# A change to a kernel

A Trainium2 kernel in raw Bass. Each change is traced through the code before it is run; then its result is given, and at the end why.

## The inputs

From the reference program:

~~~python
D_MODEL = 1024
BATCH = 1
SEQ = 512
DEPTH = 1
MEM_LEN = 256
MIX_WIDTH = D_MODEL
HGRN_WIDTH = MIX_WIDTH // 2
MLSTM_WIDTH = MIX_WIDTH - HGRN_WIDTH
HGRN_HEADS = 4
HGRN_HEAD_DIM = HGRN_WIDTH // HGRN_HEADS
MLSTM_HEADS = 4
MLSTM_HEAD_DIM = MLSTM_WIDTH // MLSTM_HEADS
CONV_WIDTH = 5
XATTN_HEADS = 4
XATTN_HEAD_DIM = D_MODEL // XATTN_HEADS
D_FF = 4 * D_MODEL
CHUNK = 64
NORM_EPS = 1e-6
MLSTM_FGATE_BIAS = 3.0
IN_SPLITS = (HGRN_WIDTH, HGRN_WIDTH, HGRN_WIDTH, HGRN_WIDTH, HGRN_WIDTH,
             MLSTM_WIDTH, MLSTM_WIDTH, MLSTM_WIDTH, MLSTM_WIDTH,
             MLSTM_HEADS, MLSTM_HEADS, MLSTM_HEADS, MLSTM_HEADS)
D_IN = 5 * HGRN_WIDTH + 4 * MLSTM_WIDTH + 4 * MLSTM_HEADS
ATT_HEADS = 8
ATT_KV_HEADS = 2
ATT_HEAD_DIM = 64
ATT_GROUP = ATT_HEADS // ATT_KV_HEADS
ATT_Q_DIM = ATT_HEADS * ATT_HEAD_DIM
ATT_KV_DIM = ATT_KV_HEADS * ATT_HEAD_DIM
WINDOW = 128
ATT_BLOCK = 128
ROPE_DIM = ATT_HEAD_DIM // 4
ROPE_THETA = 500000.0
GLA_HEADS = 4
EPS = 1e-6
def setup_inputs(seed=0):
    out = dict(first_inputs(seed))
    for name, value in second_inputs(seed + 1).items():
        if name != "x":
            out[name + "_2"] = value
    return out
def setup_inputs(seed=0):
    import zlib
    import numpy as np
    out = dict(_drawn_inputs(seed))
    spreads = {}
    factors = {'norm_xattn': 7.923,
     'norm_mem': 4.104,
     'mlstm_conv_b': 5.558,
     'attn_sink_2': 57.519,
     'norm_ple_2': 3.007}
    for name, (base, spread) in spreads.items():
        noise = np.random.default_rng([zlib.crc32(name.encode()), seed]).standard_normal(out[name].shape)
        drawn = base * np.exp(spread * noise) if base else spread * noise
        out[name] = __import__('jax').numpy.asarray(drawn.astype(out[name].dtype))
    for name, factor in factors.items():
        out[name] = (out[name] * factor).astype(out[name].dtype)
    return out
~~~

## The kernel

This version passes the check below. Parts that the changes do not touch are left out, as marked.

~~~python
from contextlib import ExitStack
from itertools import chain
import numpy as np
import concourse.bass as bass
from concourse import mybir
ALU = mybir.AluOpType
ACT = mybir.ActivationFunctionType
F32 = mybir.dt.float32
F32R = mybir.dt.float32r
I32 = mybir.dt.int32
AX = mybir.AxisListType
P = 128
S = 512
D = 1024
ST = S // P
KT = D // P
# ... lines 17 to 35 left out
STAGES = [("norm_mix", KT), ("proj_h", 20), ("gz", 1), ("hgrn", HG_OPS, LEFT), ("proj_m", 16, RIGHT),
# ... lines 37 to 42 left out
          ("proj_v", 8, RIGHT), ("alpha", 8, LEFT), ("gatt", 8, RIGHT), ("yatt", 8), ("gla", GLA_OPS, LEFT),
          ("proj_r", 8 + 8, RIGHT), ("turn_gla", KT, LEFT),
# ... lines 45 to 47 left out
COLUMNS = ((("norm_mix", "norm_mix", 0, 8), ("norm_xattn", "norm_xattn", 0, 8), ("norm_mem", "norm_mem", 0, 8), ("norm_mlp", "norm_mlp", 0, 8),
            ("norm_mix_2", "norm_mix_2", 0, 8), ("norm_ffn_2", "norm_ffn_2", 0, 8), ("norm_ple_2", "norm_ple_2", 0, 8),
            ("b_qf", "b_in", 0, 12), ("b_mqk", "b_in", 2560, 8), ("conv_w", "mlstm_conv_w", 0, 40), ("conv_b", "mlstm_conv_b", 0, 8)),
           (("mix_g", "hgrn_norm", 0, 4), ("mix_g2", "mlstm_norm", 0, 4), ("gla_g", "gla_norm_2", 0, 8),
            ("bias_f", "gla_gate_bias_fwd_2", 0, 4), ("bias_b", "gla_gate_bias_bwd_2", 0, 4)))
BASE, BANK, USE = {}, [], []
_uses = [0] * 8
for _name, _count, *_where in STAGES:
    BASE[_name] = len(BANK)
    _where = _where[0] if _where else tuple(range(8))
    for _i in range(_count):
        BANK.append(_where[_i % len(_where)])
        USE.append(_uses[BANK[-1]])
        _uses[BANK[-1]] += 1
def program(nc, A, out):
    ctx = ExitStack()
    with ctx:
        build(nc, ctx, A, out)
def build(nc, ctx, A, out):
    def sb(name, shape, dt=F32):
        return ctx.enter_context(nc.sbuf_tensor(name, shape, dt))
    x_keep = nc.dram_tensor("x_keep", (S, D), F32, kind="Internal").ap()
    p_keep = nc.dram_tensor("p_keep", (P, 8 * 512), F32, kind="Internal").ap()
    def sem(name):
        return ctx.enter_context(nc.semaphore(name))
    arena_at = -(-nc.sbuf_base // 32) * 32
    arena = sb("arena", [P, ARENA])
    arena_r = nc.alloc_sbuf_tensor_at("arena_r", [P, ARENA], F32R, offset=arena_at)
    X = sb("X", [P, ST, D])
    shared_at = -(-nc.sbuf_base // 32) * 32
    shared = sb("shared", [P, 4 * PANEL])
# ... lines 79 to 81 left out
    ident = sb("ident", [P, P])
    ones = sb("ones", [P, S])
    chunk_mask = sb("chunk_mask", [P, 4 * CW])
    levels_m = sb("levels_m", [P, 2, len(LEVELS), 64])
    tri = sb("tri", [P, 3, P])
# ... lines 87 to 92 stand in the diff
    class Area:
        def __init__(self, at=0, of=None):
            self.at, self.of = at, arena if of is None else of
        def take(self, *dims):
            n = int(np.prod(dims))
            a = self.of[:, self.at:self.at + n]
            self.at += n
            assert self.at <= ARENA, self.at
            if len(dims) == 1:
                return a
            names = "abcdef"[:len(dims)]
            return a.rearrange(f"p ({' '.join(names)}) -> p {' '.join(names)}", **dict(zip(names, dims)))
    bank_full = [sem(f"bank_full{i}") for i in range(8)]
# ... lines 106 to 112 stand in the diff
            sems[name] = sem(name)
        return sems[name]
# ... lines 115 to 120 left out
    def bank_written(eng, n):
        eng.wait_ge(bank_full[BANK[n]], USE[n] + 1)
    def bank_take(eng, n):
        bank_written(eng, n)
# ... lines 125 to 127 left out
    def bank_done(eng, n):
        eng.wait_ge(bank_free[BANK[n]], USE[n] + 1)
    def release_own(eng, ins, n):
        bank_release(ins, n)
        bank_done(eng, n)
    class Chain:
        def __init__(self, eng, name):
            self.eng, self.sem, self.n = eng, sem(name), 0
        def __call__(self, ins):
            self.n += 1
# ... lines 138 to 152 stand in the diff
    part_used = sem("part_used")
    def add(w, c0, n, base, groups=4, k0=0, kt=KT, closes=True, split=True):
        nonlocal own_signals, split_count
        count = min(4, kt)
        kp = kt // count
        first = len(parts)
        for q in range(count):
            last = closes and q == count - 1
            src = w[0, (k0 + q * kp) * P:(k0 + (q + 1) * kp) * P, c0:c0 + n].rearrange("(k p) n -> p k n", p=P)
# ... lines 162 to 165 left out
            parts.append(dict(src=src, kp=kp, n=n, k0=q * kp, split=split_count if split else 0,
                              bank=base + groups - 1 if last else None, signal=own_signals))
        panels.append(dict(parts=range(first, len(parts)), base=base, groups=groups, closes=closes))
    def stage(name, w, cols, base=None, **kw):
        PB[name] = len(panels)
        for i, c0 in enumerate(cols):
            add(w, c0, 512, (BASE[name] if base is None else base) + 4 * i, **kw)
    W1, W2 = A["w_in"], A["w_in_2"]
    stage("proj_h", W1, range(0, 2560, 512))
    stage("proj_m", W1, range(2560, 4608, 512))
    PB["xk"] = len(panels)
    for i in range(2):
        add(A["w_xkv"], 512 * i, 512, BASE["xk%d" % i])
    PB["xv"] = len(panels)
    for i in range(2):
        add(A["w_xkv"], D + 512 * i, 512, BASE["xv"] + 2 * i, groups=MT_)
    stage("out1", A["w_out"], (0, 512))
    stage("xqkv", A["w_xq"], (0, 512))
    stage("xout", A["w_xo"], (0, 512))
    for half in range(2):
        stage("up%d" % half, A["w_up"], range(2048 * half, 2048 * half + 2048, 512))
        PB["down%d" % half] = len(panels)
        for i in range(2):
            for k in range(2):
                add(A["w_down"], i * 512, 512, BASE["down%d" % half] + 4 * i, k0=(2 * half + k) * KT, closes=k == 1)
    PB["proj_a"] = len(panels)
    add(W2, 0, 512, BASE["proj_a"])
    add(W2, 512, 256, BASE["proj_a"] + 4)
    stage("proj_g", W2, (768, 1280))
    stage("proj_v", W2, (1792, 2304))
# ... lines 196 to 203 left out
    late = len(parts)
# ... lines 205 to 210 left out
    def part_done(eng, p):
        if parts[p]["bank"] is not None:
            bank_written(eng, parts[p]["bank"])
        else:
            eng.wait_ge(part_used, parts[p]["signal"])
# ... lines 216 to 220 left out
    COL = {}
    for which in range(2):
        at = 0
        for name, _, _, count in COLUMNS[which]:
# ... lines 225 to 227 left out
        which, c = COL[name]
# ... lines 229 to 232 left out
    sink = small[:, 96:104]
    pos_f = small[:, 104:108]
    sm_a, sm_b, sm_c, sm_d = (small[:, 112 + 16 * i:128 + 16 * i] for i in range(4))
    pos_i = small[:, 180:184].bitcast(I32)
    invf = small[:, 184:192]
# ... lines 238 to 259 left out
    WG = Area(vm_at).take(KT, P)
# ... lines 261 to 286 left out
    def first_act(act):
        act.wait_ge(S_("consts"), 1)
        act.activation(small[:, 19:20], eps_, ACT.Sqrt)
        for j in range(ST + 1):
            if j < ST:
                act.wait_ge(S_("x_in%d" % j), 16)
                act.activation(XS[:, j, :], X[:, j, :], ACT.Square, scale=1.0 / 32.0, accum_out=mean8[:, 0, 0, j:j + 1]).then_inc(S_("first_sq"), 1)
# ... lines 294 to 319 left out
    eight = lambda name: range(BASE[name], BASE[name] + 8)
    def fused_act(act, tag, added, gain, dst, base, whole=False):
# ... lines 322 to 330 left out
        for i in range(2):
            act.activation(half(XS, ST - 1, i), half(X, ST - 1, i), ACT.Copy, scale=inv[:, 0, ST - 1:ST]).then_inc(S_("fused_xa"), 1)
# ... lines 333 to 339 left out
    def fused_dve(dve, link, tag, added, gain, dst, base, whole=False):
# ... lines 341 to 366 left out
    def final_mix_act(act, added):
# ... lines 368 to 379 left out
        for i in range(2):
            act.activation(half(XS, ST - 1, i), half(XS, ST - 1, i), ACT.Copy, scale=inv[:, 1, ST - 1:ST]).then_inc(S_("fused_xa"), 1)
        for d in range(KT):
            evac_hi(act, BASE["norm_mix2"] + d, XTS[:, 0, d, :], par("norm_mix_2", d))
    def final_mix_dve(dve, link, added):
        dve.wait_ge(S_("nf_in"), 16)
        for i in range(2):
            for j in range(ST):
# ... lines 388 to 390 left out
                dve.tensor_tensor(half(XS, j, i), half(X, j, i), bc[:, i * 512:(i + 1) * 512], ALU.mult).then_inc(S_("xg"), 1)
# ... lines 392 to 413 left out
    class Hidden:
        def __init__(self, first):
            self.first = first
    def product(pe, w, x, fm, toks=S, cn=512, ready=None):
        for _ in product_steps(pe, w, x, fm, toks, cn, ready):
            pass
    def product_steps(pe, w, x, fm, toks=S, cn=512, ready=None):
        panel = panels[w]
        for p in panel["parts"]:
# ... lines 423 to 436 left out
            for g in range(panel["groups"]):
# ... lines 438 to 440 left out
                for kk in range(part["kp"]):
                    k = part["k0"] + kk
                    for a, b in pairs:
# ... lines 444 to 446 left out
                        else:
                            j, c0 = g % ST, g // ST * 512
# ... lines 449 to 461 left out
    def split_parts_of(pool, link, name, count=None, skip=0, takes_over=False):
        todo = [p for w in range(PB[name], next_stage(name)) for p in panels[w]["parts"] if parts[p]["split"]]
        if takes_over:
            pool.wait_ge(S_("w_split"), parts[todo[skip]]["split"] - 1)
        for p in todo[skip:None if count is None else skip + count]:
            pool.wait_ge(raw_full[p % 4], 16 * (p // 4 + 1))
            s_ = parts[p]["split"]
            if s_ > 2:
                part_done(pool, split_parts[s_ - 3])
            hi, lo = split_slot(p)
            link(pool.tensor_tensor(hi, raw(p), small[:, 18:19].to_broadcast([P, hi.shape[1]]), ALU.add))
            pool.tensor_tensor(lo, raw(p), hi.bitcast(F32), ALU.subtract).then_inc(S_("w_split"), 1)
            split_turn[0] += 1
# ... lines 475 to 500 left out
        for _ in range(count):
            next(steps, None)
    def gates_product(pe, w, bank, n, count):
        pe.wait_ge(S_("gates_split"), count)
# ... lines 505 to 509 left out
    def evac_hi(act, n, dst, gain=1.0, toks=S):
        bank = bank_take(act, n)
        act.activation(dst, bank[:, 0:toks], ACT.Copy, scale=gain).then_inc(S_("x_hi"), 1)
# ... lines 513 to 606 left out
    def hg_act(act):
        hi, done = [2], [0]
        def keys_of(m):
# ... lines 610 to 612 left out
            act.activation(HK, NLK[:, d, :, c * C:(c + 1) * C], ACT.Exp, scale=-1.0).then_inc(S_("h_k"), 1)
# ... lines 614 to 619 left out
        for m in range(2 * ST):
            d, i, c = chunk_of(m)
            cv = hg_view(CH, d, c)
            for l, b in enumerate(LEVELS):
# ... lines 624 to 628 left out
                act.activation(k, k, ACT.Exp, scale=-1.0 if d == 0 else 1.0).then_inc(S_("h_e"), 1)
# ... lines 630 to 781 left out
        for _ in steps:
# ... lines 783 to 832 left out
    def mix_turn(pe, n0, d0, count=4):
# ... lines 834 to 843 left out
    def conv_silu(act, part):
# ... lines 845 to 849 left out
        act.drain().then_inc(S_("conv"), 4)
    def conv_taps(dve, link, part):
# ... lines 852 to 858 left out
        dve.sem_inc(S_("conv_y"), 4)
# ... lines 860 to 865 left out
    def mix_act(act, link, hi):
# ... lines 867 to 870 left out
        act.dma_start(MEMX, A["mem"].rearrange("a (j p) d -> p (a j) d", p=P)).then_inc(S_("mem_in"), 16)
# ... lines 872 to 893 left out
        act.activation(RE[0:64, :], RE[0:64, :], ACT.Exp, scale=-1.0).then_inc(S_("rows"), 1)
# ... lines 895 to 897 left out
        act.drain().then_inc(S_("cols"), 1)
# ... lines 899 to 909 left out
        act.dma_start(X[:, :, :], A["x"].rearrange("a (j p) d -> p (a j) d", p=P)).then_inc(S_("x_again"), 16)
# ... lines 911 to 951 left out
    def mix_dve(dve, link):
# ... lines 953 to 961 left out
        dve.sem_inc(S_("r_a"), 1)
# ... lines 963 to 982 left out
        dve.sem_inc(S_("mt"), 1)
# ... lines 984 to 1007 left out
        for h in range(H):
# ... lines 1009 to 1012 left out
            for d in range(2):
                dve.sem_inc(bank_free[BANK[spread(h, d)]], 1)
# ... lines 1015 to 1056 left out
    ZW = Area(0).take(KT, P)
    ZWS = Area(KT * P, arena_r).take(2, KT, P)
    ZT = Area(3 * KT * P).take(S)
    UP = Area(3 * KT * P + S).take(S)
# ... lines 1061 to 1073 left out
    SCO = a.take(2, ST, 384)
    PRO = a.take(3, ST, 384)
# ... lines 1076 to 1084 stand in the diff
    cg_at = sco_at + KT * S
    a = Area(cg_at + 2 * H * ST * CW)
    MID, NMID, END = (a.take(2, H, ST) for _ in range(3))
    a = Area(gla_at)
    QE, KE, KF = (a.take(H, C) for _ in range(3))
    QF, AT_, KDT_ = ([a.take(H, C) for _ in range(2)] for _ in range(3))
    GST = a.take(H, 256)
    SQD = [a.take(256) for _ in range(2)] + [levels_m.rearrange("p d l x -> p (d l x)")[:, 256 * i:256 * i + 256] for i in range(2)]
    GR = [bc[:, :].rearrange("p (j x) -> p j x", j=ST), Area(ST * D).take(ST, 512)]
# ... lines 1094 to 1104 left out
    XG = [a.take(KT, P) for _ in range(2)]
    OH = [a.take(ST, 2, CAP) for _ in range(2)]
    AOH = [a.take(2, S) for _ in range(2)]
# ... lines 1108 to 1112 left out
    ring = [a.take(XPANEL) for _ in range(6)]
    ring += [shared[:, i * XPANEL:(i + 1) * XPANEL] for i in (2, 3, 0, 1, 4, 5, 6, 7)]
    assert len(ring) == RING
# ... lines 1116 to 1120 left out
    PS_ = [arena[:, hg_at + 512 * i:hg_at + 512 * i + 512] for i in range(6)] + [bc[:, 512 * i:512 * i + 512] for i in range(2)]
# ... lines 1122 to 1133 left out
    NH = 8
# ... lines 1135 to 1141 left out
    att_bank = {x: BASE["attn"] + i for i, x in enumerate(att_order)}
# ... lines 1143 to 1188 left out
    def attn_act(act):
        done, place = [0], {x: k for k, x in enumerate(att_order)}
        for h in range(NH + 2):
            if h < NH:
# ... lines 1193 to 1199 left out
                act.activation(att_cell(sm_d, h), att_cell(sm_b, h), ACT.Exp, bias=sink[:, h:h + 1]).then_inc(S_("aexp"), 1)
# ... lines 1201 to 1213 left out
    def attn_dve(dve, link):
        dve.memset(SCO[:, :, 0, 0:P], NEG)
        link(dve.memset(SCO[:, :, ST - 1, 2 * P:3 * P], NEG))
        for h in range(NH + 3):
# ... lines 1218 to 1223 left out
            if h < NH:
# ... lines 1225 to 1234 left out
                dve.tensor_scalar(att_cell(sm_b, h), att_cell(sm_a, h), sink[:, h:h + 1], -1.0, ALU.max, ALU.mult).then_inc(S_("amax"), 1)
# ... lines 1236 to 1304 left out
    def gla_act(act, link):
# ... lines 1306 to 1357 left out
        act.drain().then_inc(S_("gr"), 1)
# ... lines 1359 to 1444 left out
    def expert_load(sp, q):
        e, c, w, i = q % 2, q // 2 % 4, q // 8 % 3, q // 24
        src = A[("w_exp_gate_2", "w_exp_up_2", "w_exp_down_2")[w]][0, 2 * i + e, 2 * c * P:(2 * c + 2) * P, :]
        if q >= RING:
            sp.wait_ge(S_("x_used"), (q - RING) // 2 + 1)
        sp.dma_start(ring[q % RING].rearrange("p (k n) -> p k n", k=2), src.rearrange("(k p) n -> p k n", p=P)).then_inc(panels_full[q // 2 % (RING // 2)], 16)
    def expert_product(pe, name, w, i):
        banks_ = [bank_claim(pe, x_bank[name, i, h]) for h in range(2)]
        for c in range(4):
# ... lines 1454 to 1468 left out
            else:
                ins.then_inc(bank_full[BANK[x_bank[name, i, 1]]], 1)
                pe.drain().then_inc(S_("x_used"), 1)
# ... lines 1472 to 1515 left out
    def expert_act(act, i):
        for h in range(2):
# ... lines 1518 to 1521 left out
            act.sem_inc(bank_free[BANK[n]], 1)
# ... lines 1523 to 1530 left out
    def expert_choice(dve, i):
# ... lines 1532 to 1534 left out
        dve.tensor_tensor(OH[i % 2], iota[:, :].unsqueeze(1).unsqueeze(1).to_broadcast(cells),
                          SLOT[:, :, 2 * i:2 * i + 2].unsqueeze(3).to_broadcast(cells), ALU.is_equal).then_inc(S_("oh"), 1)
        dve.wait_ge(S_("oh"), i + 1)
        dve.tensor_tensor(AOH[i % 2][:, 0].rearrange("p (j e c) -> p j e c", j=ST, e=2), OH[i % 2],
                          AFF[:, :, 2 * i:2 * i + 2].unsqueeze(3).to_broadcast(cells), ALU.mult).then_inc(S_("aoh"), 1)
    def expert_gathered(dve, i):
        if i == PAIRS:
            return
        which, c0 = COL["norm_ffn_2"]
        for half in range(2):
            n = x_bank["x", i, half]
            bank = bank_take(dve, n)
            gain = PT[:, which, c0 + 4 * half:c0 + 4 * half + 4].unsqueeze(2).to_broadcast([P, 4, P])
# ... lines 1548 to 1551 left out
    def expert_dve(dve, i):
# ... lines 1553 to 1555 left out
        for h in range(2):
# ... lines 1557 to 1562 left out
            dve.sem_inc(bank_free[BANK[n]], 1)
# ... lines 1564 to 1569 left out
    def ple_evacuate(act, g):
        bank = bank_take(act, ple[g])
# ... lines 1572 to 1578 stand in the diff
        def rest(name, skip=2):
            split_parts_of(pool, link, name, skip=skip)
        def split_gates(w, parts_):
            shape = list(parts_.shape)[2:]
            w = w.rearrange("p (j r) n -> p j (r n)", j=shape[0])
            link(pool.tensor_tensor(parts_[:, 0], w, small[:, 18:19].unsqueeze(2).to_broadcast([P] + shape), ALU.add))
            pool.tensor_tensor(parts_[:, 1], w, parts_[:, 0].bitcast(F32), ALU.subtract).then_inc(S_("gates_split"), 1)
        pool.memset(small[:, :], 0.0).then_inc(S_("zeroed"), 1)
        link(pool.memset(ident[:, :], 0.0))
# ... lines 1588 to 1604 stand in the diff
        pool.memset(tri[:, :, :], 1.0)
        link(pool.memset(band[:, :, :], 0.0))
        split_lo(pool, link, "proj_h", lo_at, 5)
        for i, (bs, st, cmul) in enumerate(((0, 1, -1), (-1, -1, 1), (0, -1, 1))):
# ... lines 1609 to 1617 left out
        for d in range(2):
            for l, b in enumerate(LEVELS):
# ... lines 1620 to 1622 left out
                link(pool.affine_select(out=m, in_=m, compare_op=ALU.is_ge, fill=0.0, base=-lo,
                                        pattern=[[-2 * b, 64 // b], [0, b]], channel_multiplier=1))
# ... lines 1625 to 1631 stand in the diff
        mix_pool(pool, link)
        rest("out1", 0)
        bank_written(pool, cell_out(H - 1, ST - 1))
# ... lines 1635 to 1673 stand in the diff
        n = BASE["gz"]
        gates_product(pe, WGS, bank_claim(pe, n), n, 1)
# ... lines 1676 to 1712 left out
        fused_pe(pe, "n5", BASE["norm_mix2"])
        turned_mix2 = range(BASE["norm_mix2"], BASE["norm_mix2"] + KT)
        product(pe, PB["proj_a"], XB, fm=False, ready=turned_mix2)
# ... lines 1716 to 1722 stand in the diff
        for i in range(6):
            n = BASE["turn_qk"] + i
            bank = bank_claim(pe, n)
            for j in range(ST):
                src = (AQ[:, j, 2 * i:2 * i + 2, :].rearrange("p h x -> p (h x)") if i < 4
# ... lines 1728 to 1736 stand in the diff
            r = slice(32 * (i // 4), 32 * (i // 4) + 16)
            bank = bank_claim(pe, n)
            bank_ready(pe.matmul(bank[:, :], UP[r, (i % 4) * P:(i % 4 + 1) * P], ZT[r, :], start=True, stop=True), n)
            run_steps(steps, 1)
        for _ in steps:
# ... lines 1742 to 1748 stand in the diff
        gla_turn(pe, 0)
        for _ in steps:
            pass
        gla_turn(pe, 1)
        for i in range(2):
            product(pe, PB["ygla"] + i, [GTS[:, b] for b in range(2)], fm=True, ready=eight("turn_gla"))
        product(pe, PB["out2"], XB, fm=False, ready=eight("ygla"))
# ... lines 1756 to 1799 left out
        fused_pe(pe, "n7", BASE["norm_ple"])
        for i in range(2):
# ... lines 1802 to 1812 stand in the diff
            bank_release(act.activation(QH[:, h, :], bank[:, :], ACT.Silu, bias=par("b_qf", h)), n)
        for d in range(2):
# ... lines 1815 to 1821 left out
            link(act.activation(t, t, ACT.Exp, scale=-1.0))
# ... lines 1823 to 1831 left out
        fused_act(act, "n2", eight("out1"), "norm_xattn", XTS, BASE["norm_x"])
# ... lines 1833 to 1836 left out
        def powers(h):
            for i in range(ST * h, ST * h + ST):
                n = BASE["xscore"] + i
                act.wait_ge(S_("xmax"), i + 1)
                bank_release(act.activation(XPA[:, i // ST, i % ST, :], banks[BANK[n]][:, 0:MEM], ACT.Exp, bias=sm_b[:, i:i + 1], scale=256 ** -0.5,
                                            accum_out=sm_c[:, i:i + 1]), n)
        def turned_powers(h):
            for k in range(MT_):
                n = BASE["xturn"] + 2 * h + k
                bank = bank_take(act, n)
                if h >= 2:
                    bank_written(act, BASE["xpv"] + 2 * (h - 2) + 1)
# ... lines 1849 to 1864 left out
        fused_act(act, "n4", eight("xout"), "norm_mlp", XTS, BASE["norm_mlp"])
        for half_ in range(2):
            for f in range(16):
                n = BASE["up%d" % half_] + f
                bank_done(act, n)
# ... lines 1870 to 1890 stand in the diff
                bank_done(act, BASE["alpha"] + 4 * d + i)
            if d:
                act.wait_ge(S_("gt_used"), 1)
            link(act.activation(GT, CG[:, d].rearrange("p h c x -> p (h c) x")[:, :, 1:CW], ACT.Abs))
            link(act.activation(GT, GT, ACT.Exp, scale=-1.0))
            act.activation(GT, GT, ACT.Ln, bias=1.0).then_inc(S_("ln_g"), 1)
        for i in range(8):
# ... lines 1898 to 1905 stand in the diff
            n = BASE["ygla"] + i
            act.wait_ge(S_("y_sum"), i + 1)
            act.activation(XTS[:, 0, i, :], banks[BANK[n]][:, :], ACT.Copy).then_inc(S_("y_hi"), 1)
        act.dma_start(X[:, :, :], x_keep.rearrange("(j p) d -> p j d", p=P)).then_inc(S_("x_back"), 16)
        act.dma_start(PIN[:, :, :], A["p_2"][0].rearrange("a (j p) d -> p (a j) d", p=P)).then_inc(S_("p_in"), 16)
        act.dma_start(WP[:, :, :], A["w_ple_2"][0].rearrange("(k p) n -> p k n", p=P)).then_inc(S_("wp_in"), 16)
        act.dma_start(WR[:, :, :], A["w_router_2"][0].rearrange("(k p) n -> p k n", p=P)).then_inc(S_("wr_in"), 16)
        act.dma_start(bc[:, D:2 * D], A["norm_final_2"].partition_broadcast(P)).then_inc(S_("gain_in"), 16)
# ... lines 1914 to 1924 left out
        act.drain().then_inc(S_("p_out"), 1)
        act.wait_ge(S_("p_out"), 1)
        act.dma_start(p_keep[:, 0:6 * 512], arena[:, hg_at:hg_at + 6 * 512]).then_inc(S_("p_kept"), 16)
        act.dma_start(p_keep[:, 6 * 512:8 * 512], bc[:, 0:D]).then_inc(S_("p_kept"), 16)
# ... lines 1929 to 1932 left out
        for i in range(2):
# ... lines 1934 to 1939 left out
            for j in range(ST):
                act.wait_ge(S_("x_ple"), i * ST + j + 1)
                last = act.activation(SQF[:, i, j, :], half(X, j, i), ACT.Square, scale=1.0 / 32.0, accum_out=mean8[:, 0, i, j:j + 1])
# ... lines 1943 to 1945 left out
        act.wait_ge(S_("end_r"), 1)
        for j in range(2):
# ... lines 1948 to 1954 stand in the diff
        dve.memset(eps_, EPS).then_inc(S_("consts"), 1)
# ... lines 1956 to 1961 stand in the diff
            bank_release(dve.tensor_scalar(CH[:, d, h, :, 1:CW], bank[:, :].rearrange("p (c x) -> p c x", x=C), par("b_qf", 4 + i), None, ALU.add), n)
        dve.wait_ge(S_("chunk_mask"), 1)
# ... lines 1964 to 1973 left out
        dve.sem_inc(S_("cum_h"), 1)
        dve.wait_ge(S_("bc_in"), 64)
        for j in range(ST):
            n = BASE["proj_h"] + 12 + j
            bank = bank_take(dve, n)
            bank_release(dve.tensor_tensor(VH[:, j, :], bank[:, :], bc[:, 0:512], ALU.add), n)
        for j in range(ST):
            n = BASE["proj_h"] + 16 + j
            bank = bank_take(dve, n)
            bank_release(dve.tensor_tensor(GATE[:, j, 0:512], bank[:, :], bc[:, 512:1024], ALU.add), n)
# ... lines 1984 to 1992 left out
        fused_dve(dve, link, "n2", eight("out1"), "norm_xattn", XTS, BASE["norm_x"])
        def shares(h):
# ... lines 1995 to 1997 left out
            dve.tensor_tensor(XPA[:, h], XPA[:, h], sm_d[:, c].unsqueeze(2).to_broadcast([P, ST, MEM]), ALU.mult).then_inc(S_("xprob"), 1)
# ... lines 1999 to 2009 left out
        fused_dve(dve, link, "n4", eight("xout"), "norm_mlp", XTS, BASE["norm_mlp"])
        for half_ in range(2):
# ... lines 2012 to 2025 left out
            if half_ == 0:
                add_dve(dve, eight("down0"))
        final_mix_dve(dve, link, BASE["down1"])
        for j in range(ST):
            n = BASE["proj_a"] + j
            bank = bank_take(dve, n)
            bank_release(dve.tensor_copy(AQ[:, j].rearrange("p h x -> p (h x)"), bank[:, :]), n)
        for j in range(ST):
# ... lines 2034 to 2059 stand in the diff
            dve.tensor_tensor(r[2], t2, cs, ALU.mult)
            link(dve.tensor_tensor(r[3], t1, sn, ALU.mult))
            dve.tensor_tensor(t1, r[0], r[1], ALU.subtract)
            link(dve.tensor_tensor(t2, r[2], r[3], ALU.add))
        ks = AKV[:, :, 0:128].rearrange("p j (g x) -> p j g x", g=2)
# ... lines 2065 to 2073 stand in the diff
            bank = bank_take(dve, n)
            bank_release(dve.tensor_scalar(CG[:, i // 4, i % 4, :, 1:CW], bank[:, :].rearrange("p (c x) -> p c x", x=C),
                                           par("bias_f" if i < 4 else "bias_b", i % 4), None, ALU.add), n)
        for d in range(2):
# ... lines 2078 to 2080 left out
            dve.sem_inc(S_("gt_used"), 1)
# ... lines 2082 to 2089 left out
        dve.tensor_tensor(OTS[:, 1], OT, OTS[:, 0].bitcast(F32), ALU.subtract).then_inc(S_("ots"), 1)
        for i in range(8):
            n = BASE["yatt"] + i
# ... lines 2093 to 2099 stand in the diff
            if i < 8:
                bank = bank_take(dve, BASE["ygla"] + i)
# ... lines 2102 to 2113 left out
        release_own(dve, dve.tensor_tensor(AFF[:, :, :], logits, sm_a[:, 0:ST].unsqueeze(2).to_broadcast([P, ST, NE]), ALU.subtract), n)
        dve.sem_inc(S_("rmax"), 1)
# ... lines 2116 to 2118 left out
        dve.tensor_tensor(AFF[:, :, :], AFF[:, :, :], sm_c[:, 0:ST].unsqueeze(2).to_broadcast([P, ST, NE]), ALU.mult).then_inc(S_("aff"), 1)
# ... lines 2120 to 2137 left out
        gain = bc[:, D:2 * D]
# ... lines 2139 to 2161 left out
    def _(sp):
        x = A["x"].rearrange("a (j p) d -> p (a j) d", p=P)
        for j in range(ST):
            sp.dma_start(X[:, j, :], x[:, j, :]).then_inc(S_("x_in%d" % j), 16)
        sp.dma_start(PT[:, :, :], A["columns"].rearrange("p (w n) -> p w n", w=2)).then_inc(S_("cols_in"), 16)
        def load(p):
            if p >= 4:
                if parts[p - 4]["split"]:
                    sp.wait_ge(S_("w_split"), parts[p - 4]["split"])
                else:
# ... lines 2172 to 2178 stand in the diff
            if q == 6:
                bank_written(sp, out2[7])
            if q == 8:
                bank_written(sp, BASE["router"])
            expert_load(sp, q)
        sp.wait_ge(S_("x_used"), x_panel(PAIRS - 1, 1, 3, 1) // 2 + 1)
        sp.dma_start(PP[:, :, :, :], p_keep.rearrange("p (i j d) -> p i j d", i=2, j=ST)).then_inc(S_("pp_in"), 16)
        for p in range(late, len(parts)):
            load(p)
        y = out.rearrange("a (j p) d -> p (a j) d", p=P)
        for n, name in ((1, "y_act"), (1, "y_dve"), (2, "y_act"), (2, "y_dve")):
            j = n - 1 if name == "y_act" else n + 1
# ... lines 2191 to 2197 stand in the diff
        'p_2', 'positions_2', 'norm_mix_2', 'w_in_2', 'gla_gate_up_fwd_2', 'gla_gate_bias_fwd_2',
        'gla_gate_up_bwd_2', 'gla_gate_bias_bwd_2', 'attn_sink_2', 'gla_norm_2', 'w_branch_attn_2',
        'w_branch_gla_2', 'w_out_2', 'norm_ffn_2', 'w_router_2', 'w_exp_gate_2', 'w_exp_up_2', 'w_exp_down_2',
        'norm_ple_2', 'w_ple_gate_2', 'w_ple_2', 'norm_final_2']
def kernel(**inputs):
    import numpy as _np
    import concourse.bacc as _bacc
    from concourse import mybir as _mybir
    from concourse.bass_utils import run_bass_kernel_spmd as _run
    nc = _bacc.Bacc("TRN2", target_bir_lowering=False, num_devices=1)
    arrays, args = {}, {}
    for name in _INS:
        a = _np.ascontiguousarray(inputs[name])
        arrays[f"in_{name}"] = a
        args[name] = nc.dram_tensor(f"in_{name}", a.shape, _mybir.dt.from_np(a.dtype), kind="ExternalInput").ap()
    cols = _np.zeros((P, 2, P), _np.float32)
    for which in range(2):
        at = 0
        for _, name, first, count in COLUMNS[which]:
            cols[:, which, at:at + count] = arrays[f"in_{name}"].reshape(-1)[first:first + count * P].reshape(count, P).T
# ... lines 2218 to 2223 stand in the diff
    program(nc, args, out)
    r = _run(nc, [arrays], core_ids=[0])
    return r.results[0]["out_0"]
~~~

## The check

Each version is built for the chip and then run in the instruction-level simulator with its race detector on. The run must end, and the outputs must be finite and agree with the reference within bounds. A version can fail by a data race, a semaphore race, a deadlock, NaN or inf, wrong values, a read of memory that it has not written, or a refusal by the build. The simulator fills memory that was never written with NaN and refuses most reads of bytes that still belong to an earlier tile.

## Change 1, to the kernel above

~~~diff
--- before.py
+++ after.py
@@ -87,6 +87,8 @@
     band = sb("band", [P, 3, P])
     iota = sb("iota", [P, CAP])
     PT = sb("PT", [P, 2, P])
+    rope = sb("rope", [P, 6, ST, 8])
+    CS_, SN_, ANG = rope[:, 0], rope[:, 1], rope[:, 2:6]
     bc = sb("bc", [P, 2048])
     small = sb("small", [P, 256])
     banks = [ctx.enter_context(nc.psum_tensor(f"bank{i}", [P, S], F32)) for i in range(8)]
@@ -106,7 +108,6 @@
     bank_free = [sem(f"bank_free{i}") for i in range(8)]
     panels_full = [sem(f"panels_full{i}") for i in range(RING // 2)]
     raw_full = [sem(f"raw_full{i}") for i in range(4)]
-    stage_end = sem("stage_end")
     sems = {}
     def S_(name):
         if name not in sems:
@@ -138,15 +139,6 @@
             ins.then_inc(self.sem, 1)
             self.eng.wait_ge(self.sem, self.n)
             return ins
-    met = []
-    class Stages:
-        def __init__(self, eng):
-            self.eng, self.n = eng, 0
-            met.append(self)
-        def __call__(self):
-            self.n += 1
-            self.eng.drain().then_inc(stage_end, 1)
-            self.eng.wait_ge(stage_end, 4 * self.n)
     panels, parts = [], []
     PB = {}
     own_signals = split_count = 0
@@ -1076,9 +1068,7 @@
     a = Area(sco_at)
     AQ = a.take(ST, 8, 64)
     KDUP = a.take(ST, 2, 2, 64)
-    CS_, SN_ = a.take(ST, 8), a.take(ST, 8)
     RT = a.take(4, ST, 8, 8)
-    ANG = a.take(4, ST, 8)
     OTS = Area(gla_at + 4 * S, arena_r).take(2, 4, S)
     MERGED = Area(sco_at).take(KT, S)
     CG = Area(sco_at + KT * S).take(2, H, ST, CW)
@@ -1572,7 +1562,6 @@
         bank_release(act.activation(PS_[g], bank[:, :], ACT.Copy), ple[g])
     @block.gpsimd
     def _(pool):
-        meet = Stages(pool)
         link = Chain(pool, "pool_own")
         def early(name):
             split_parts_of(pool, link, name, count=2)
@@ -1588,17 +1577,10 @@
         pool.affine_select(out=ident[:, :], in_=ident[:, :], compare_op=ALU.not_equal, fill=1.0, base=0,
                            pattern=[[-1, P]], channel_multiplier=1).then_inc(S_("ident"), 1)
         early("proj_h")
-        for i, c0 in enumerate((1536, 2048, 3584, 4096)):
-            pool.dma_start(bc[:, i * 512:(i + 1) * 512], A["b_in"][0, c0:c0 + 512].partition_broadcast(P)).then_inc(S_("bc_in"), 16)
-        pool.dma_start(sink, A["attn_sink_2"][0].partition_broadcast(P)).then_inc(S_("sink_in"), 16)
-        pool.dma_start(pos_i, A["positions_2"].rearrange("a (j p) -> p (a j)", p=P), allow_slow_non_contiguous=True).then_inc(S_("sink_in"), 16)
         link(pool.memset(chunk_mask[:, :], 1.0))
         for d in range(2):
             pool.memset(CH[:, d, :, :, 0:1], 0.0)
         pool.memset(chunk_mask[:, :].rearrange("p (c x) -> p c x", c=4)[:, :, 0:1], 0.0).then_inc(S_("chunk_mask"), 1)
-        link(pool.memset(WG[:, :, :], 0.0))
-        for q in range(4):
-            pool.dma_start(WG[:, :, 32 * q:32 * q + 4], W1[0, :, 4608 + 4 * q:4612 + 4 * q].rearrange("(k p) n -> p k n", p=P)).then_inc(S_("wg_in"), 16)
         lo_at = [2]
         split_lo(pool, link, "proj_h", lo_at, 4)
         pool.memset(ones[:, :], 1.0)
@@ -1625,7 +1607,7 @@
                 pool.affine_select(out=m, in_=m, compare_op=ALU.is_ge, fill=0.0, base=hi,
                                    pattern=[[2 * b, 64 // b], [0, b]], channel_multiplier=-1)
         assert lo_at[0] == 20
-        pool.wait_ge(S_("wg_in"), 64)
+        pool.wait_ge(S_("wg_in"), 16)
         split_gates(WG, WGS)
         early("proj_m")
         hg_pool(pool, link)
@@ -1635,39 +1617,22 @@
         pool.dma_start(bc[:, 0:D], A["norm_final"].partition_broadcast(P)).then_inc(S_("nf_in"), 16)
         for name in ("xqkv", "xout", "up0", "down0", "up1", "down1"):
             rest(name, 0)
-        bank_written(pool, BASE["norm_mix2"] + KT - 1)
-        link(pool.memset(ZW[:, :, :], 0.0))
-        zc = W2[0, :, 3840:3872].rearrange("(k p) n -> p k n", p=P)
-        for i in range(2):
-            pool.dma_start(ZW[:, :, 32 * i:32 * i + 16], zc[:, :, 16 * i:16 * i + 16]).then_inc(S_("zw_in"), 16)
-        for i, nm in enumerate(("gla_gate_up_fwd_2", "gla_gate_up_bwd_2")):
-            pool.dma_start(UP[32 * i:32 * i + 16, :], A[nm][0]).then_inc(S_("up_in"), 16)
         rest("proj_a", 0)
-        pool.wait_ge(S_("zw_in"), 32)
+        pool.wait_ge(S_("zw_in"), 16)
         split_gates(ZW, ZWS)
-        early("proj_g")
-        meet()
-        split_parts_of(pool, link, "proj_g", skip=2, count=2)
-        pool.wait_ge(S_("up_in"), 32)
-        meet()
-        rest("proj_g", 4)
+        rest("proj_g", 0)
         rest("proj_v", 0)
-        early("gatt")
-        meet()
+        bank_written(pool, att_bank["turn", NH - 1, 2])
         for d in range(2):
             pool.memset(CG[:, d, :, :, 0:1], 0.0)
         pool.drain().then_inc(S_("cg_zero"), 1)
-        rest("gatt")
-        rest("yatt", 0)
-        early("proj_r")
-        meet()
-        rest("proj_r")
+        for name in ("gatt", "yatt", "proj_r"):
+            rest(name, 0)
         rest("ygla", 0)
         rest("out2", 0)
         rest("ple_gate", 0)
     @block.tensor
     def _(pe):
-        meet = Stages(pe)
         first_pe(pe)
         for i in range(5):
             product(pe, PB["proj_h"] + i, XB, fm=i < 3, ready=eight("norm_mix") if i == 0 else None)
@@ -1716,7 +1681,6 @@
         product(pe, PB["proj_a"] + 1, XB, fm=False, cn=256, ready=turned_mix2)
         n = BASE["z"]
         gates_product(pe, ZWS, bank_claim(pe, n), n, 2)
-        meet()
         steps = chain(*(product_steps(pe, PB["proj_g"] + i, XB, fm=i < 2) for i in range(4)))
         run_steps(steps, rope_steps)
         pe.wait_ge(S_("roped"), 1)
@@ -1728,9 +1692,10 @@
                        else KDUP[:, j, i - 4].rearrange("p u x -> p (u x)"))
                 ins = pe.transpose(bank[:, j * P:(j + 1) * P], src, ident[:, :])
             bank_ready(ins, n)
-        meet()
+        for i in range(6):
+            bank_done(pe, BASE["turn_qk"] + i)
         attn_pe(pe, steps)
-        meet()
+        pe.wait_ge(S_("up_in"), 32)
         steps = chain(*(product_steps(pe, PB["gatt"] + i, XB, fm=True) for i in range(2)))
         for i in range(8):
             n = BASE["alpha"] + i
@@ -1742,7 +1707,6 @@
             pass
         pe.wait_ge(S_("ots"), 1)
         product(pe, PB["yatt"], [OTS[:, b] for b in range(2)], fm=True)
-        meet()
         steps = chain(*(product_steps(pe, PB["proj_r"] + i, XB, fm=i < 2) for i in range(4)))
         gla_pe(pe, steps)
         run_steps(steps, 8)
@@ -1802,11 +1766,13 @@
             product(pe, PB["ple_gate"] + i, XB, fm=False, ready=eight("norm_ple"))
     @block.scalar
     def _(act):
-        meet = Stages(act)
         link = Chain(act, "act_own")
         first_act(act)
         hi = [2]
         split_hi(act, "proj_h", hi, 6)
+        act.wait_ge(S_("ang"), 1)
+        act.activation(SN_, ANG[:, 0], ACT.Sin)
+        act.activation(CS_, ANG[:, 0], ACT.Sin, scale=0.5).then_inc(S_("sin"), 1)
         for h in range(H):
             n = BASE["proj_h"] + h
             bank = bank_take(act, n)
@@ -1870,21 +1836,20 @@
                 link(act.activation(HR[:, f % 4, :], HR[:, f % 4, :], ACT.Square))
                 act.activation(HTS[:, 0, f, :], HR[:, f % 4, :], ACT.Copy).then_inc(S_("ht_hi"), 1)
         final_mix_act(act, BASE["down1"])
+        act.dma_start(ZW[:, :, :], A["z_weights"].rearrange("p (k n) -> p k n", k=KT)).then_inc(S_("zw_in"), 16)
+        for i, nm in enumerate(("gla_gate_up_fwd_2", "gla_gate_up_bwd_2")):
+            act.dma_start(UP[32 * i:32 * i + 16, :], A[nm][0]).then_inc(S_("up_in"), 16)
         act.wait_ge(S_("x_final"), 1)
         act.dma_start(x_keep.rearrange("(j p) d -> p j d", p=P), X[:, :, :]).then_inc(S_("x_kept"), 16)
         bank = bank_take(act, BASE["z"])
         bank_release(act.activation(ZT[0:48, :], bank[0:48, :], ACT.Copy), BASE["z"])
-        meet()
-        act.wait_ge(S_("ang"), 1)
-        act.activation(SN_[:, :, :], ANG[:, 0], ACT.Sin)
-        act.activation(CS_[:, :, :], ANG[:, 0], ACT.Sin, scale=0.5).then_inc(S_("sin"), 1)
         for i in range(6):
             n = BASE["turn_qk"] + i
             bank = bank_take(act, n)
             bank_release(act.activation(QT[:, i, :] if i < 4 else KTT[:, i - 4, :], bank[:, :], ACT.Copy), n)
-        meet()
         attn_act(act)
-        meet()
+        for h in (NH - 2, NH - 1):
+            bank_done(act, att_bank["out", h, 0])
         act.activation(OTS[:, 0], OT, ACT.Copy).then_inc(S_("ot_hi"), 1)
         for d in range(2):
             for i in range(4):
@@ -1898,8 +1863,8 @@
             n = BASE["gatt"] + i
             bank = bank_take(act, n)
             bank_release(act.activation(MERGED[:, i, :], bank[:, :], ACT.Sigmoid), n)
-        meet()
         act.wait_ge(S_("x_kept"), 16)
+        act.wait_ge(S_("ots"), 1)
         gla_act(act, link)
         act.activation(SGG, SGG, ACT.Sigmoid).then_inc(S_("sgg"), 1)
         for i in range(8):
@@ -1948,7 +1913,6 @@
             act.activation(X[:, j, :], XS[:, j, :], ACT.Copy, scale=inv[:, 0, j:j + 1]).then_inc(S_("y_act"), 1)
     @block.vector
     def _(dve):
-        meet = Stages(dve)
         link = Chain(dve, "dve_own")
         freq = (500000.0 ** (-np.arange(0, 16, 2, dtype=np.float32) / np.float32(16))).astype(np.float32)
         dve.wait_ge(S_("zeroed"), 1)
@@ -1956,6 +1920,22 @@
         for i in range(8):
             dve.memset(invf[:, i:i + 1], float(freq[i]))
         first_dve(dve, link)
+        dve.wait_ge(S_("sink_in"), 32)
+        link(dve.tensor_copy(pos_f, pos_i))
+        link(dve.tensor_tensor(ANG[:, 0], pos_f.unsqueeze(2).to_broadcast([P, ST, 8]), invf.unsqueeze(1).to_broadcast([P, ST, 8]), ALU.mult))
+        link(dve.tensor_scalar(ANG[:, 1], ANG[:, 0], float(1 / (2 * np.pi)), None, ALU.mult))
+        link(dve.tensor_copy(ANG[:, 2].bitcast(I32), ANG[:, 1]))
+        link(dve.tensor_copy(ANG[:, 1], ANG[:, 2].bitcast(I32)))
+        c1 = 6.28125
+        c2 = float(np.float32(np.round((2 * np.pi - c1) * 2 ** 21) / 2 ** 21))
+        c3 = float(2 * np.pi - c1 - c2)
+        for c in (c1, c2, c3):
+            link(dve.scalar_tensor_tensor(ANG[:, 0], ANG[:, 1], -c, ANG[:, 0], ALU.mult, ALU.add))
+        link(dve.tensor_scalar(ANG[:, 0], ANG[:, 0], 3.1415925, -3.1415925, ALU.min, ALU.max))
+        dve.sem_inc(S_("ang"), 1)
+        dve.wait_ge(S_("sin"), 1)
+        link(dve.tensor_tensor(CS_, CS_, CS_, ALU.mult))
+        link(dve.tensor_scalar(CS_, CS_, -2.0, 1.0, ALU.mult, ALU.add))
         for i in range(8):
             d, h, n = i // 4, i % 4, BASE["proj_h"] + 4 + i
             bank = bank_take(dve, n)
@@ -2034,26 +2014,12 @@
             n = BASE["proj_a"] + 4 + j
             bank = bank_take(dve, n)
             bank_release(dve.tensor_copy(AKV[:, j, :], bank[:, 0:256]), n)
-        meet()
-        link(dve.tensor_copy(pos_f, pos_i))
-        link(dve.tensor_tensor(ANG[:, 0], pos_f.unsqueeze(2).to_broadcast([P, ST, 8]), invf.unsqueeze(1).to_broadcast([P, ST, 8]), ALU.mult))
-        link(dve.tensor_scalar(ANG[:, 1], ANG[:, 0], float(1 / (2 * np.pi)), None, ALU.mult))
-        link(dve.tensor_copy(ANG[:, 2].bitcast(I32), ANG[:, 1]))
-        link(dve.tensor_copy(ANG[:, 1], ANG[:, 2].bitcast(I32)))
-        c1 = 6.28125
-        c2 = float(np.float32(np.round((2 * np.pi - c1) * 2 ** 21) / 2 ** 21))
-        c3 = float(2 * np.pi - c1 - c2)
-        for c in (c1, c2, c3):
-            link(dve.scalar_tensor_tensor(ANG[:, 0], ANG[:, 1], -c, ANG[:, 0], ALU.mult, ALU.add))
-        link(dve.tensor_scalar(ANG[:, 0], ANG[:, 0], 3.1415925, -3.1415925, ALU.min, ALU.max))
-        dve.sem_inc(S_("ang"), 1)
-        dve.wait_ge(S_("sin"), 1)
-        link(dve.tensor_tensor(CS_[:, :, :], CS_[:, :, :], CS_[:, :, :], ALU.mult))
-        link(dve.tensor_scalar(CS_[:, :, :], CS_[:, :, :], -2.0, 1.0, ALU.mult, ALU.add))
+        for n in eight("proj_a"):
+            bank_done(dve, n)
         for x, nh in ((AQ, 8), (AKV[:, :, 0:128].rearrange("p j (h x) -> p j h x", h=2), 2)):
             t1, t2 = x[:, :, :, 0:8], x[:, :, :, 8:16]
-            cs = CS_[:, :, :].unsqueeze(2).to_broadcast([P, ST, nh, 8])
-            sn = SN_[:, :, :].unsqueeze(2).to_broadcast([P, ST, nh, 8])
+            cs = CS_.unsqueeze(2).to_broadcast([P, ST, nh, 8])
+            sn = SN_.unsqueeze(2).to_broadcast([P, ST, nh, 8])
             r = [RT[:, i, :, 0:nh, :] for i in range(4)]
             dve.tensor_tensor(r[0], t1, cs, ALU.mult)
             dve.tensor_tensor(r[1], t2, sn, ALU.mult)
@@ -2065,9 +2031,8 @@
         for u in range(2):
             last = dve.tensor_copy(KDUP[:, :, :, u, :], ks)
         last.then_inc(S_("roped"), 1)
-        meet()
+        bank_written(dve, BASE["turn_qk"] + 5)
         attn_dve(dve, link)
-        meet()
         dve.wait_ge(S_("cg_zero"), 1)
         for i in range(8):
             n = BASE["alpha"] + i
@@ -2093,7 +2058,6 @@
             bank = bank_take(dve, n)
             bank_done(dve, BASE["gatt"] + i)
             bank_release(dve.tensor_tensor(MERGED[:, i, :], bank[:, :], MERGED[:, i, :], ALU.mult), n)
-        meet()
         gla_dve(dve, link)
         dve.wait_ge(S_("sgg"), 1)
         for i in range(9):
@@ -2172,7 +2136,15 @@
                     part_done(sp, p - 4)
             part = parts[p]
             sp.dma_start(raw(p).rearrange("p (k n) -> p k n", k=part["kp"]), part["src"]).then_inc(raw_full[p % 4], 16)
-        for p in range(late):
+        for p in range(4):
+            load(p)
+        for i, c0 in enumerate((1536, 2048, 3584, 4096)):
+            sp.dma_start(bc[:, i * 512:(i + 1) * 512], A["b_in"][0, c0:c0 + 512].partition_broadcast(P)).then_inc(S_("bc_in"), 16)
+        sp.wait_ge(S_("zeroed"), 1)
+        sp.dma_start(sink, A["attn_sink_2"][0].partition_broadcast(P)).then_inc(S_("sink_in"), 16)
+        sp.dma_start(pos_i, A["positions_2"].rearrange("a (j p) -> p (a j)", p=P), allow_slow_non_contiguous=True).then_inc(S_("sink_in"), 16)
+        sp.dma_start(WG[:, :, :], A["g_weights"].rearrange("p (k n) -> p k n", k=KT)).then_inc(S_("wg_in"), 16)
+        for p in range(4, late):
             load(p)
         bank_done(sp, BASE["ygla"] + 7)
         for q in range(2 * 4 * 3 * PAIRS):
@@ -2191,7 +2163,6 @@
             sp.wait_ge(S_(name), n)
             sp.dma_start(y[:, j, :], X[:, j, :]).then_inc(S_("stored"), 16)
         sp.wait_ge(S_("stored"), 16 * ST)
-    assert len({m.n for m in met}) == 1, [m.n for m in met]
     assert split_turn[0] == split_count
 _INS = ['x', 'mem', 'norm_mix', 'norm_xattn', 'norm_mem', 'norm_mlp', 'norm_final', 'w_in', 'b_in', 'hgrn_lb_logits',
         'hgrn_norm', 'mlstm_conv_w', 'mlstm_conv_b', 'mlstm_norm', 'w_out', 'w_xq', 'w_xkv', 'w_xo', 'w_up', 'w_down',
@@ -2218,6 +2189,14 @@
             at += count
     for q in range(4):
         cols[32 * q:32 * q + 4, 1, P - 1] = arrays["in_b_in"][0, 4608 + 4 * q:4612 + 4 * q]
+    gw, zw = (_np.zeros((P, KT, P), _np.float32) for _ in range(2))
+    for q in range(4):
+        gw[:, :, 32 * q:32 * q + 4] = arrays["in_w_in"][0, :, 4608 + 4 * q:4612 + 4 * q].reshape(KT, P, 4).transpose(1, 0, 2)
+    for i in range(2):
+        zw[:, :, 32 * i:32 * i + 16] = arrays["in_w_in_2"][0, :, 3840 + 16 * i:3856 + 16 * i].reshape(KT, P, 16).transpose(1, 0, 2)
+    for name, a in (("g_weights", gw), ("z_weights", zw)):
+        arrays[f"in_{name}"] = a.reshape(P, KT * P)
+        args[name] = nc.dram_tensor(f"in_{name}", (P, KT * P), _mybir.dt.float32, kind="ExternalInput").ap()
     arrays["in_columns"] = cols.reshape(P, 2 * P)
     args["columns"] = nc.dram_tensor("in_columns", (P, 2 * P), _mybir.dt.float32, kind="ExternalInput").ap()
     out = nc.dram_tensor("out_0", (1, S, D), _mybir.dt.float32, kind="ExternalOutput").ap()
~~~

### Trace

1. The hunks, in order.
- `rope` [P, 6, ST, 8] is new; `CS_`, `SN_`, `ANG` become slices of it and leave the arena.
- `stage_end`, `met`, `Stages` and every `meet()` on four engines go.
- `RT` moves down behind `KDUP`.
- Pool loses the `bc`, `sink`, `pos_i`, WG, ZW and UP loads. `wg_in` becomes 16, `zw_in` 16, and CG zeroing waits on bank `att_bank["turn", NH-1, 2]`.
- PE waits for six `turn_qk` releases, then for `up_in` 32 before alpha.
- ACT takes the sines early, issues the ZW and UP DMAs, and waits for two `out` banks and for `ots`.
- DVE computes the angles after `first_dve`, waits on the `proj_a` releases and waits on `turn_qk`+5.
- SP issues bc, sink, positions and WG after its first four parts.
- The host packs `g_weights` and `z_weights`.

2. Host packing. Is the layout the old DMA's? Old: `W1[0, :, 4608+4q:4612+4q]` through `"(k p) n -> p k n"`. New: the (1024, 4) slice reshapes to (8, 128, 4), and `transpose(1, 0, 2)` gives [p, k, n], stored at columns 32q..32q+3. The z slices are 3840..3855 and 3856..3871, at columns 0..15 and 32..47. Both arrays start as zeros, so the removed memsets of WG and ZW are covered. Names `in_g_weights` and `in_z_weights` are in `arrays`, and both are in `args`. The values are the same.

3. SP start. `load(0..3)` waits for nothing and the four bc DMAs wait for nothing. `sp.wait_ge(S_("zeroed"), 1)` precedes `sink` (small columns 96..103) and `pos_i` (180..183), because Pool's first instruction zeroes all of `small`. DVE's own `invf` memsets are at 184..191, disjoint. `sink_in` collects 32 and DVE waits for 32; `bc_in` collects 64 and is waited at 64; WG collects 16 and is waited at 16. The Trainium skill's DMA page says partial counts identify no transfer; each wait here takes the full sum. WG was formerly written by Pool with no wait on a compute engine beyond early splitting, so the new time is not materially different in the printed order. The bc case is alike.

4. Can the early sine exchange deadlock? DVE finishes `first_dve`, waits `sink_in` (SP only), increments `ang` and waits for `sin`. ACT reaches `ang` after `split_hi(act, "proj_h", hi, 6)` from 2, which looks like parts 2..5. Two split slots exist by `if s_ > 2: part_done(... split_parts[s_ - 3])`, so part 7 needs part 5 consumed. Parts 0..3 feed panel 0 and 4..7 feed panel 1, outputs 0..7, which need only the eight norm_mix banks. Those are emptied in the first functions, before either engine reaches the exchange. DVE evacuation of outputs 4..11 is not needed by part 7. Pool supplies the lo parts without waiting for DVE's angles. No cycle appears; `split_hi` itself is left out.

5. Sine values. `ANG` is [P, 4, ST, 8]; `ANG[:, 0]` is [P, ST, 8], matching `CS_` and `SN_`. Each range reduction step is linked, then ACT writes SN and CS and signals on the second; ACT is strict FIFO. DVE squares CS after `sin`. Rope reads them much later. The tensor is private, so nothing can overwrite it in between. It adds 6*4*8*4 = 768 bytes per partition; the total cannot be formed from the printed lines.

6. ZW and UP. Previously Pool waited `bank_written(norm_mix2 + KT - 1)`. Now ACT issues them after `final_mix_act`, whose last loop is `evac_hi(act, BASE["norm_mix2"] + d, ...)` for d to 7, with `bank_take` on each. The same event guards the area. Pool waits `zw_in` 16 before writing ZWS. PE waits `gates_split` 2 as before, and `up_in` 32 precedes the first UP matmul. Closed.

7. ZT for alpha. ACT writes `ZT[0:48]`, then evacuates the six `turn_qk` banks. PE waits for all six releases, which are later on the same FIFO engine, so ZT is complete. The same waits make QT and KTT ready for `attn_pe`.

8. The arena around `sco_at`. AQ takes 2048 floats, KDUP 1024 and RT 1024: 4096 in all, ending exactly where CG begins (`sco_at + KT * S`). Before the change, the sum was 4288. So RT no longer reaches CG. DVE's rope reads AQ and AKV after `bank_done` on all eight proj_a outputs, its own completions. KDUP's last copy raises `roped`; the Chain waits earlier in rope complete AQ.

9. `attn_dve` memsets SCO, possibly over AQ. `bank_written(dve, BASE["turn_qk"] + 5)` follows the last transpose reading AQ and KDUP, and PE matmuls complete in program order. ACT writes PRO only after `amax` from DVE.

10. CG column zeroing. It may fall on PRO, if `sco_at` is SCO's start: SCO 3072, PRO 4608, ending at 7680. Pool waits for the last head's turn block 2, when PE has read PRO for that head, presuming 2 is the last. With CW = 129, CG ends at 4096 + 4128 = 8224, past 7680. What lies in that tail is defined in lines left out, so it stays open. DVE writes CG only after alpha banks, which follow all of `attn_pe`.

11. Pool liveness. `rest("proj_g", 0)` and `rest("proj_v", 0)` feed `attn_pe`'s steps, then Pool waits for the last turn. PE needs no Pool work to reach it beyond those splits. gatt comes after `cg_zero`; PE's alpha loop steps on gatt, and DVE waits `cg_zero`, raised earlier. No circle.

12. OTS. ACT waits for `out` banks of heads 6 and 7, so DVE's OT writes are complete through FIFO order, then copies to `OTS[:, 0]`. MERGED is written after gatt banks, behind `attn_pe` on PE; SCO and PRO readers are finished by then.

13. Start of GLA. OTS occupies gla_at+2048..6144. QE, KE, KF fill 0..1536 and `QF[1]` starts at 2048. DVE reaches `gla_dve` after taking all eight yatt banks, so PE's OTS reads are over. ACT waits only for `ots`, while PE may still read OTS in yatt. Does ACT write at 2048 or above before DVE's first GLA signal? Its body is left out. AT and KDT come from PE banks issued after yatt. ACT's `ots` wait covers the low region, where OT lies. This is the thinnest place, without a demonstrated fault.

14. Semaphore reuse. `bank_done` and `bank_written` count monotonic uses; the next increment on a bank comes only after it is reclaimed, so a new waiter cannot be met by a different one. With `met` and its assert both deleted, no name is left dangling.

15. Weighing. No certain fault appears in the printed lines. The riskiest new accesses are ACT's first GLA writes over OTS, closed only in part by `act.wait_ge(S_("ots"), 1)`, and the CG zeroing, closed by `bank_written(pool, att_bank["turn", NH - 1, 2])`. If either is insufficient, a data race would come first. The forecast is a pass.

Verdict before the run: it passes the check (chance of passing: 77 in 100).

### Result

The version passed the check.

## Why change 1 passed

A near version failed with a data race:

~~~text
RaceCondition: Single-core race (core 0)
WRITE(small) without proper synchronization with prior op WRITE(small) which is Pool instruction #5, but this WRITE is only synchronized with Pool instructions through #4. The current op is SDMA packets on HWDGE queue of SP (qSPDynamicHW) engines 0,1,2,3,4,5,6,7,8,9,10,11,12,13,14,15 (#13 on engine 0).
Prior Instruction I-54 :  PL Memset out=[dt.float32@small_set:[[256, 128], [1, 256]]] mode=Const constant=0  update:S[zeroed]++1
[cut]
~~~

From that version to this one (the hunks that bear on the fault; 10 others are left out):

~~~diff
--- before.py
+++ after.py
@@ -2150,4 +2141,5 @@
         for i, c0 in enumerate((1536, 2048, 3584, 4096)):
             sp.dma_start(bc[:, i * 512:(i + 1) * 512], A["b_in"][0, c0:c0 + 512].partition_broadcast(P)).then_inc(S_("bc_in"), 16)
+        sp.wait_ge(S_("zeroed"), 1)
         sp.dma_start(sink, A["attn_sink_2"][0].partition_broadcast(P)).then_inc(S_("sink_in"), 16)
         sp.dma_start(pos_i, A["positions_2"].rearrange("a (j p) -> p (a j)", p=P), allow_slow_non_contiguous=True).then_inc(S_("sink_in"), 16)
~~~

The easiest thing to break was the move of the `sink` and `pos_i` loads from Pool to SP. The first instruction in the Pool block, `pool.memset(small[:, :], 0.0).then_inc(S_("zeroed"), 1)`, clears all 256 columns of `small`. `sink` is `small[:, 96:104]` and `pos_i` is `small[:, 180:184]`. In the old kernel Pool issued both DMAs itself, after `early("proj_h")` and its linked waits on later Pool instructions. On SP, program order gives no order against Pool, so `sp.wait_ge(S_("zeroed"), 1)` is what keeps them behind the memset.

The near version lacks only that line at this place. Its message names the memset (I-54, Pool instruction #5, out `small_set`, update `S[zeroed]++1`) and a write of `small` by SP's HWDGE queue, synchronized with Pool only through #4. The DMA is likely the `sink` load, which SP issues first of the two; the message does not name its source.

The rule comes from the message, and from the Trainium skill's architecture page, by which engines synchronize only through semaphores. On a chip, a memset landing late could erase the loaded values (not run).

Ten other hunks between the two versions are not printed, and the failing run shows nothing about them. The pass shows that the waits present in this version suffice for the checker.

The trace in hindsight. The forecast was right. Step 3 decided the case: it names the `zeroed` wait and the columns it protects, which is the line the near version lacked.

One statement in step 3 is false: WG was "formerly written by Pool with no wait on a compute engine beyond early splitting". The old code also had `link(pool.memset(chunk_mask[:, :], 1.0))` and `link(pool.memset(WG[:, :, :], 0.0))` before those DMAs, and each link waits on `pool_own`.

Steps 4, 10 and 13 rested on left-out lines or a guess: the body of `split_hi`, the value of `sco_at` with the tail of CG past 7680, and the first writes of `gla_act`. The pass settles these doubts for the simulator only. The space total that step 5 left open is settled by the successful build.

To carry over. When DMAs move from the engine that cleared their buffer to another queue, check that the new issuing engine is ordered after that clear, as here by a wait on its semaphore, even where the clear is the first instruction in its engine's block.
